# A change to a kernel

A Trainium2 kernel in Tile. Each change is traced through the code before it is run; then its result is given, and at the end why.

## The inputs

From the reference program:

~~~python
D_MODEL = 1024
BATCH = 1
SEQ = 1024
DEPTH = 1
CHUNK = 64
CONV_DIM = D_MODEL // 2
CONV_WIDTH = 31
N_HEADS = 8
HEAD_DIM = 64
ATT_DIM = N_HEADS * HEAD_DIM
QBLOCK = 128
D_FF = ((8 * D_MODEL + 3 * 256 - 1) // (3 * 256)) * 256
EPS = 1e-6
IN_COLS = 2 * CONV_DIM + 3 * ATT_DIM + 2 * D_MODEL
kernel_name = "hybrid_conformer_conv_stickbreaking_block"
_drawn_inputs = setup_inputs
def setup_inputs(seed: int = 0) -> dict:
    key = jax.random.key(seed)
    ks = jax.random.split(key, 20)
    f32 = jnp.float32
    def w(k, shape, fan_in):
        return jax.random.normal(k, shape, f32) * (fan_in ** -0.5)
    def gain(k, n):
        return 1.0 + 0.05 * jax.random.normal(k, (n,), f32)
    def bias(k, n):
        return 0.02 * jax.random.normal(k, (n,), f32)
    return {
        'x': jax.random.normal(ks[0], (BATCH, SEQ, D_MODEL), f32),
        'norm_mix_pre': gain(ks[1], D_MODEL),
        'w_in': w(ks[2], (D_MODEL, IN_COLS), D_MODEL),
        'conv_dw_w': w(ks[3], (CONV_WIDTH, CONV_DIM), CONV_WIDTH),
        'conv_dw_b': bias(ks[4], CONV_DIM),
        'conv_ln_g': gain(ks[5], CONV_DIM),
        'conv_ln_b': bias(ks[6], CONV_DIM),
        'w_conv_branch': w(ks[7], (CONV_DIM, D_MODEL), CONV_DIM),
        'b_conv_branch': bias(ks[8], D_MODEL),
        'w_att_branch': w(ks[9], (ATT_DIM, D_MODEL), ATT_DIM),
        'w_out': w(ks[10], (D_MODEL, D_MODEL), D_MODEL),
        'norm_mix_post': gain(ks[11], D_MODEL),
        'norm_ffn_pre': gain(ks[12], D_MODEL),
        'w_ffn_up': w(ks[13], (D_MODEL, 2 * D_FF), D_MODEL),
        'w_ffn_down': w(ks[14], (D_FF, D_MODEL), D_FF),
        'norm_ffn_post': gain(ks[15], D_MODEL),
    }
def setup_inputs(seed=0):
    import zlib
    import numpy as np
    out = dict(_drawn_inputs(seed))
    spreads = {}
    factors = {'conv_ln_b': 4.867, 'b_conv_branch': 3.19}
    for name, (base, spread) in spreads.items():
        noise = np.random.default_rng([zlib.crc32(name.encode()), seed]).standard_normal(out[name].shape)
        drawn = base * np.exp(spread * noise) if base else spread * noise
        out[name] = __import__('jax').numpy.asarray(drawn.astype(out[name].dtype))
    for name, factor in factors.items():
        out[name] = (out[name] * factor).astype(out[name].dtype)
    return out
~~~

## The kernel

This version passes the check below. Parts that the changes do not touch are left out, as marked.

~~~python
from contextlib import ExitStack
import concourse.bass as bass
import concourse.tile as tile
from concourse import mybir
from concourse._compat import with_exitstack
F32 = mybir.dt.float32
F32R = mybir.dt.float32r
BF16 = mybir.dt.bfloat16
AF = mybir.ActivationFunctionType
ALU = mybir.AluOpType
PSUM = bass.MemoryType.PSUM
DRAM = bass.MemoryType.DRAM
P = 128
S = 1024
D = 1024
NT = S // P
NK = D // P
HALF = 512
CONV_W = 31
NCB = 4
# ... lines 21 to 27 stand in the diff
QSCALE = 0.125
ROOT = 1.0 / 32.0
VG, VF, VLG, VLB, VDB, VBB = 0, 8, 16, 20, 24, 28
NVEC = 36
@with_exitstack
def layer_kernel(ctx, tc, x, vecs, dww, gains, ident_d, mask_d, wv, wi, wbr, wo, wu, wd, out):
    nc = tc.nc
    PE, V, A, G, SP = nc.tensor, nc.vector, nc.scalar, nc.gpsimd, nc.sync
    def pool(name, bufs=1, **kw):
        return tc.tile_pool(name=name, bufs=bufs, reuse_waits="tile", **kw)
    const = ctx.enter_context(pool("const"))
    smp = ctx.enter_context(pool("smp"))
    wst = ctx.enter_context(pool("wst"))
    big_ctx = ExitStack()
    big = big_ctx.enter_context(pool("big"))
    work_ctx = ExitStack()
    work = work_ctx.enter_context(pool("work"))
    drp = ctx.enter_context(tc.tile_pool(name="drp", bufs=1, space=DRAM))
    x1d = drp.tile([S, D], F32, name="x1d")
# ... lines 47 to 51 left out
    hH = big.tile([P, NK, S], F32R, name="hH")
    hL = big.tile([P, NK, S], F32R, name="hL")
    def load_w(src, pl=None, bufs=2, n=1024, sub=None):
        pl = pl or wst
        raw = wst.tile([P, 1024], F32, name="wraw", tag="wraw", bufs=2)[:, 0:n]
        SP.dma_start(out=raw, in_=src)
        wh = pl.tile([P, n], F32R, name="wh", tag="wh", bufs=bufs)
        wl = pl.tile([P, n], F32R, name="wl", tag="wl", bufs=bufs)
        A.activation(out=wh, in_=raw, func=AF.Copy)
        (sub or G).tensor_tensor(out=wl, in0=raw, in1=wh.bitcast(F32), op=ALU.subtract)
        return wh, wl
    def mm3(ps, steps, first=True, last=True):
        n = len(steps)
        for j, (lh, ll, rh, rl) in enumerate(steps):
            PE.matmul(ps, lhsT=lh, rhs=rh, start=(first and j == 0), stop=False)
            PE.matmul(ps, lhsT=lh, rhs=rl, start=False, stop=False)
        for j, (lh, ll, rh, rl) in enumerate(steps):
            PE.matmul(ps, lhsT=ll, rhs=rh, start=False, stop=(last and j == n - 1))
    def dense_T(w, c, ps, rhs=None, nk=NK):
        wh, wl = w
        cs = slice(c * HALF, (c + 1) * HALF)
        steps = []
# ... lines 74 to 78 left out
    def w4(nm):
        return work.tile([P, S + 32], F32, name=nm, tag="w4", bufs=3)
    def small(nm, n=1):
# ... lines 82 to 89 left out
        G.tensor_tensor(out=r, in0=v, in1=mhalf if n == 1 else mhalf.broadcast_to([P, n]), op=ALU.pow)
        return r
    def transpose_split(psp, tag, src, tb):
        for half in range(2):
            tp = psp.tile([P, 4, P], F32, name="tp", tag=tag)
# ... lines 95 to 108 left out
    def v_block(ws, tb):
        ps = psd.tile([P, HALF], F32, name="psv", tag="d")
        steps = []
        for k in range(NK):
            wh, wl = ws[k // 4]
# ... lines 114 to 121 left out
        src = ps[:, 0:256].rearrange("p (h d) -> p h d", d=64)
        A.activation(out=v[:, :, 0:64], in_=src, func=AF.Copy)
        V.tensor_tensor(out=v[:, :, 64:128], in0=src, in1=v[:, :, 0:64].bitcast(F32), op=ALU.subtract)
        return v
    vts = []
    with pool("prep") as pp:
# ... lines 128 to 133 left out
        def fetch(tb):
            xts[tb] = w4("xt")[:, 0:D]
            for cs in parts_of(tb):
                SP.dma_start(out=xts[tb][:, cs], in_=x[tb * P:(tb + 1) * P, cs])
            if tb == 0:
                SP.dma_start(out=ident, in_=ident_d)
                SP.dma_start(out=gpre, in_=gains[0:1, :].broadcast_to([P, D]))
        def pre(tb):
            if tb > 1:
                fetch(tb)
            xt = xts[tb]
            parts = parts_of(tb)
            junk = pp.tile([P, D], BF16, name="junk", tag="junk", bufs=1)
            sst = small("sst", 2)
# ... lines 148 to 156 left out
        wvt.append(load_w(wv[0, 0], pp, sub=V))
        pre(1)
        wvt.append(load_w(wv[0, 1], pp, sub=V))
        for tb in range(1, NT):
            if tb + 1 < NT:
                pre(tb + 1)
            transpose_split(psz, "z", xts[tb], tb)
            vts.append(v_block(wvt, tb - 1))
        vts.append(v_block(wvt, NT - 1))
    SP.dma_start(out=mask, in_=mask_d)
    SP.dma_start(out=vec, in_=vecs)
    SP.dma_start(out=dw, in_=dww)
    ap_ = att_ctx.enter_context(pool("attp"))
    att_raw = [arp.tile([P, S], F32, name=f"ar{p}", tag="ar", bufs=4) for p in range(4)]
    qfix = []
    for n in range(2):
        q = ap_.tile([P, HALF + 4], F32, name=f"qf{n}", tag=f"qf{n}")
        G.memset(q[:, HALF:HALF + 1], 1.0)
        qfix.append(q)
    qturn = [0]
    def k_tiles():
        return [ap_.tile([P, S], F32R, name="kst", tag="kq", bufs=6) for _ in range(2)]
    def k_chunk(w, ks, c):
        cs = slice(c * HALF, (c + 1) * HALF)
        ps = psd.tile([P, HALF], F32, name="psk", tag="d")
        dense_T(w, c, ps)
        for par in range(2):
            t = ks[par]
            r = slice(par * 64, par * 64 + 64)
            o = slice(64 - par * 64, 128 - par * 64)
            A.activation(out=t[r, cs], in_=ps[r, :], func=AF.Copy)
            V.tensor_tensor(out=t[o, cs], in0=ps[r, :], in1=t[r, cs].bitcast(F32), op=ALU.subtract)
    def q_tiles():
        return [ap_.tile([P, S], F32R, name="qh", tag="kq", bufs=6) for _ in range(2)], ap_.tile([P, S], F32R, name="ql", tag="ql", bufs=2)
    def q_chunk(w, qs, c):
        cs = slice(c * HALF, (c + 1) * HALF)
        ps = psd.tile([P, HALF], F32, name="psq", tag="d")
        dense_T(w, c, ps)
        qh, ql = qs
        for par in range(2):
            th = qh[par]
            r = slice(par * 64, par * 64 + 64)
# ... lines 199 to 205 stand in the diff
        r = slice(par * 64, par * 64 + 64)
        ts_ = slice(i * P, (i + 1) * P)
        nn = max(n, 256)
# ... lines 209 to 215 stand in the diff
        q = qfix[qturn[0] % len(qfix)]
        qturn[0] += 1
        R = ap_.tile([P, HALF + 8], F32, name="R", tag="R", bufs=RBUFS)
        A.activation(out=q[:, 0:n], in_=z[:, 0:n], func=AF.Sigmoid, scale=-1.0)
        A.activation(out=sg[:, 0:n], in_=z[:, 0:n], func=AF.Sigmoid)
        if diag:
            d = q[:, 0:n][:, ::-1]
            V.tensor_tensor_scan(out=R[:, 3:3 + n][:, ::-1], data0=d, data1=d, initial=1.0, op0=ALU.mult, op1=ALU.bypass)
            G.memset(R[:, 3 + n:4 + n], 0.0)
            V.tensor_tensor(out=R[:, 4:3 + n], in0=sg[:, 0:n - 1], in1=R[:, 4:3 + n], op=ALU.mult)
        else:
            d = q[:, 1:n + 1][:, ::-1]
            V.tensor_tensor_scan(out=R[:, 4:4 + n][:, ::-1], data0=d, data1=d, initial=carry, op0=ALU.mult, op1=ALU.bypass)
            G.tensor_tensor(out=R[:, 4:4 + n], in0=sg[:, 0:n], in1=R[:, 4:4 + n], op=ALU.mult)
        return R
    def rows_of(h, m, qk):
        rows = []
        for ii in range(2):
            i = 2 * m + ii
            n_all = (i + 1) * P
            if n_all > HALF:
                r1 = chunk(h % 2, qk, i, 1, n_all - HALF, True, None)
                r0 = chunk(h % 2, qk, i, 0, HALF, False, r1[:, 3:4])
                rows.append((r0, r1))
            else:
                rows.append((chunk(h % 2, qk, i, 0, n_all, True, None), None))
# ... lines 242 to 246 left out
    def av_step(h, m, b, aH, aL, vt):
# ... lines 248 to 251 left out
        for jj in range(2):
            j = 2 * b + jj
            PE.matmul(av, lhsT=vt[j][:, hh, :], rhs=aH[:, jj, :], start=(j == 0), stop=False)
            PE.matmul(av, lhsT=vt[j][:, hh, :], rhs=aL[:, jj, :], start=False, stop=(j == 2 * m + 1))
        if m % 2 == 1 and b == m:
            cs = slice((m // 2) * HALF, (m // 2 + 1) * HALF)
            o = slice((h % 2) * 64, (h % 2) * 64 + 64)
            tmp = ap_.tile([64, HALF], F32, name="avt", tag="avt", bufs=1)
            A.activation(out=tmp, in_=avs[0][64:128, :], func=AF.Copy)
            dst = att_raw[h // 2][o, cs].rearrange("p (u i q) -> p u i q", i=2, q=P)
            for ii in range(2):
                V.tensor_tensor(out=dst[:, :, ii, :], in0=halves(avs[0][0:64, :])[:, :, 1 - ii, :], in1=halves(tmp)[:, :, 1 - ii, :], op=ALU.add)
# ... lines 264 to 266 left out
    def weigh(h, m, rows, vt, mid=None):
        for b in range(m + 1):
            tp = pst.tile([P, 2, 2, P], F32, name="tpa", tag="tp")
            n = 3 if b == m else 4
            for jj in range(2):
                j = 2 * b + jj
                for ii in range(2):
                    if jj == 0 or ii == 1 or b < m:
                        src = rows[ii][j // 4]
                        o = 4 + (j % 4) * P
                        PE.transpose(out=tp[:, jj, 1 - ii, :], in_=src[:, o:o + P], identity=ident)
            aH = ap_.tile([P, 2, 256], F32R, name="aH", tag="aH", bufs=ABUFS)
            aL = ap_.tile([P, 2, 256], F32R, name="aL", tag="aL", bufs=ABUFS)
            flat = [t.rearrange("p a b -> p (a b)") for t in (aH, aL)]
            tpf = tp.rearrange("p a b c -> p (a b c)")[:, 0:n * P]
            A.activation(out=flat[0][:, 0:n * P], in_=tpf, func=AF.Copy)
            V.tensor_tensor(out=flat[1][:, 0:n * P], in0=tpf, in1=flat[0][:, 0:n * P].bitcast(F32), op=ALU.subtract)
            if n == 3:
                for t in flat:
                    G.memset(t[:, n * P:4 * P].bitcast(F32), 0.0)
            pend.append((h, m, b, aH, aL, vt))
            drain(1)
            if mid and b == 1:
                mid()
    fills = {}
    def at(idx, fn, *args):
        fills.setdefault(idx, []).append((fn, args))
    wts, pairs = {}, {}
    def load_pair(pr, what):
        wts[what] = load_w(wi[(12 if what == "k" else 8) + pr])
        if what == "k":
# ... lines 298 to 304 stand in the diff
        wts[f"v{kk}"] = load_w(wv[1, kk])
    def v2_block(tb):
        vts2.append(v_block([wts["v0"], wts["v1"]], tb))
    us = []
    def load_glu(cb, what):
        wts[what] = load_w(wi[{"g": 4, "a": 0, "t": 28}[what] + cb])
        if what == "g":
            u = w4("u")
            G.memset(u[:, 0:CONV_W - 1], 0.0)
            us.append(u)
    def glu_chunk(cb, what, c, bank):
        ps = bank("psg")
        dense_T(wts[what], c, ps)
        dst = us[cb][:, CONV_W - 1 + c * HALF:CONV_W - 1 + (c + 1) * HALF]
        if what == "g":
            A.activation(out=dst, in_=ps, func=AF.Sigmoid)
        else:
            V.tensor_tensor(out=dst, in0=ps, in1=dst, op=ALU.mult)
    def bank_d(nm):
        return psd.tile([P, HALF], F32, name=nm, tag="d")
# ... lines 325 to 331 left out
    for pr, (l0, l1, c0, c1, c2, c3) in ((1, (2, 3, 4, 6, 8, 9)), (2, (10, 11, 12, 13, 14, 15)), (3, (19, 20, 21, 23, 24, 25))):
        at(l0, load_pair, pr, "k")
        at(l1, load_pair, pr, "q")
        at(c0, pair_chunk, pr, "k", 0)
        at(c1, pair_chunk, pr, "q", 0)
        at(c2, pair_chunk, pr, "k", 1)
        at(c3, pair_chunk, pr, "q", 1)
# ... lines 339 to 341 left out
    for tb in range(NT):
# ... lines 343 to 357 left out
    for idx in range(4 * NH + 1):
# ... lines 359 to 364 left out
        if prev:
            mid = (lambda: glu_chunk(1, "a", 1, bank_d)) if cur is None else None
# ... lines 367 to 371 left out
    def bank(nm):
        return ps8.tile([P, HALF], F32, name=nm, tag="d")
    with pool("mix") as mp:
# ... lines 375 to 384 left out
        def dw_ops(cb):
# ... lines 386 to 388 left out
            def first():
# ... lines 390 to 397 left out
            ops = [(first, ())]
# ... lines 399 to 412 left out
        def att_split(pr):
            th = mp.tile([P, S], F32R, name="attH", tag="hl", bufs=8)
# ... lines 415 to 435 left out
        order = [("t", 0), ("t", 1), ("g", 2), ("a", 2), ("t", 2), ("g", 3), ("a", 3), ("t", 3), ("t", 4), ("t", 5), ("t", 6), ("t", 7)] + [("c", d) for d in range(NK)]
# ... lines 437 to 450 left out
        for pr in range(4):
# ... lines 452 to 455 left out
        for kind, j in order:
# ... lines 457 to 461 left out
            if kind == "t":
                w2 = next_branch()
                mg = mp.tile([P, S], F32, name="mg", tag="mg", bufs=8)
                for c in range(2):
                    cs = slice(c * HALF, (c + 1) * HALF)
# ... lines 467 to 496 left out
        for c in range(2):
            cs = slice(c * HALF, (c + 1) * HALF)
# ... lines 499 to 502 left out
        for cb in range(NCB):
            for c in range(2):
                cs = slice(c * HALF, (c + 1) * HALF)
# ... lines 506 to 511 left out
        V.tensor_tensor(out=sqs[3], in0=sqs[2], in1=sqs[3], op=ALU.add)
        V.tensor_tensor(out=sqs[3], in0=sqs[1], in1=sqs[3], op=ALU.add)
# ... lines 514 to 516 left out
        for tb in range(NT):
# ... lines 518 to 522 left out
        for cb in range(NCB):
            for c in range(2):
                cs = slice(c * HALF, (c + 1) * HALF)
# ... lines 526 to 530 left out
            V.tensor_tensor(out=sy, in0=accs[cb], in1=sy, op=ALU.mult)
            th = mp.tile([P, S], F32R, name="yH", tag="hl", bufs=8)
            tl = mp.tile([P, S], F32R, name="yL", tag="hl", bufs=8)
            A.activation(out=th, in_=sy, func=AF.Copy)
            V.tensor_tensor(out=tl, in0=sy, in1=th.bitcast(F32), op=ALU.subtract)
            yHL.append((th, tl))
        def conv_out(d):
            w2 = next_branch()
            for c in range(2):
                cs = slice(c * HALF, (c + 1) * HALF)
                pb = bank("pb")
                dense_T(w2, c, pb, yHL, 4)
                sgt = gates[d][c]
                V.scalar_tensor_tensor(out=sgt, in0=pb, scalar=vec[:, VBB + d:VBB + d + 1], in1=sgt, op0=ALU.add, op1=ALU.mult)
                V.tensor_tensor(out=merged[d][:, cs], in0=merged[d][:, cs], in1=sgt, op=ALU.add)
        def merge_split(d):
            for c in range(2):
                cs = slice(c * HALF, (c + 1) * HALF)
                A.activation(out=hH[:, d, cs], in_=merged[d][:, cs], func=AF.Copy)
                V.tensor_tensor(out=hL[:, d, cs], in0=merged[d][:, cs], in1=hH[:, d, cs].bitcast(F32), op=ALU.subtract)
# ... lines 551 to 554 left out
            gate_half(d, 1)
        for d in range(NK):
            conv_out(d)
            if d + ahead < NK:
                gate_half(d + ahead, 0)
                gate_half(d + ahead, 1)
                if d + ahead == NK - 1:
                    for k in range(2):
                        wos.append(load_w(wo[k]))
                    for dd in range(d + 1):
                        merge_split(dd)
            else:
                merge_split(d)
    mix_ctx.close()
    tctx = ExitStack()
# ... lines 570 to 578 stand in the diff
        tsl, es = slice(tb * P, (tb + 1) * P), slice(e * HALF, (e + 1) * HALF)
        for d in ds:
            PE.matmul(pb, lhsT=hH[:, d, tsl], rhs=wos[d][0][:, es], start=(d == 0), stop=False)
            PE.matmul(pb, lhsT=hL[:, d, tsl], rhs=wos[d][0][:, es], start=False, stop=False)
            PE.matmul(pb, lhsT=hH[:, d, tsl], rhs=wos[d][1][:, es], start=False, stop=(d == NK - 1))
# ... lines 584 to 589 stand in the diff
        pos_[tb] = [bank("po"), bank("po")]
    for d in range(NK):
        for tb in range(2):
            for e in range(2):
                out_steps(tb, e, [d], pos_[tb][e])
    normed = {}
    def post(tb):
        tsl = slice(tb * P, (tb + 1) * P)
        xt = op_.tile([P, D], F32, name="xr", tag="xr", bufs=3)
        SP.dma_start(out=xt, in_=x[tsl, :])
        sst = small("sst", 2)
        x1 = w4("x1")[:, 0:D]
        for e in range(2):
            es = slice(e * HALF, (e + 1) * HALF)
            A.activation(out=x1[:, es], in_=pos_[tb][e], func=AF.Square, scale=ROOT, accum_out=sst[:, e:e + 1])
        r = power_of(sst[:, 0:1], 1, sst[:, 1:2])
        for e in range(2):
            es = slice(e * HALF, (e + 1) * HALF)
            V.scalar_tensor_tensor(out=x1[:, es], in0=pos_[tb][e], scalar=r, in1=gpost[:, es], op0=ALU.mult, op1=ALU.mult)
        V.tensor_tensor(out=x1, in0=x1, in1=xt, op=ALU.add)
        SP.dma_start(out=x1d[tsl, :], in_=x1)
        ssq = small("ssq")
        A.activation(out=xt, in_=x1, func=AF.Square, scale=ROOT, accum_out=ssq)
        r2 = power_of(ssq)
        V.scalar_tensor_tensor(out=xt, in0=x1, scalar=r2, in1=gffn, op0=ALU.mult, op1=ALU.mult)
        normed[tb] = xt
    FIRST, LATER = slice(0, HALF), slice(HALF, S)
    B11 = (hH[:, 0:4, FIRST], hL[:, 0:4, FIRST])
    B21 = (hH[:, 4:8, FIRST], hL[:, 4:8, FIRST])
# ... lines 619 to 624 stand in the diff
            k = half * 4 + kk
            ins = PE.transpose(out=tp[:, kk, :], in_=normed[tb][:, k * P:(k + 1) * P], identity=ident)
            if pin[0]:
                tc.keep_in_program_order(ins)
        return tp
    pin = [False]
    def operands(tb):
        ps = slice((tb % 4) * P, (tb % 4) * P + P)
        def at_(t):
            return [o[:, :, ps] for o in t]
        def as_f32(t):
            return t.bitcast(F32)
        if tb < 4:
            for half, t in ((0, B11), (1, B21)):
                tp = flip(tb, half)
                h, l = at_(t)
# ... lines 641 to 678 stand in the diff
        wl = pl.tile([P, n], F32R, name="wl", tag=f"{tag}l", bufs=bufs)
        A.activation(out=wh, in_=src, func=AF.Copy)
        (low or G).tensor_tensor(out=wl, in0=src, in1=wh.bitcast(F32), op=ALU.subtract)
        return wh, wl
    def prep_a(f):
        raws[f] = [wst.tile([P, 1024], F32, name="rg", tag="wraw", bufs=2)]
        SP.dma_start(out=raws[f][0], in_=wu[f])
        w = split(raws[f][0], wst)
# ... lines 687 to 709 stand in the diff
        raws[f].append(fp.tile([P, 1024], F32, name="ru", tag="ru", bufs=2))
        SP.dma_start(out=raws[f][1], in_=wu[f + NFB])
    def prep_b(f):
        rg, ru = raws[f]
        s12 = fp.tile([P, 1024], F32, name="s12", tag="s", bufs=2)
        s1, s2 = s12[:, 0:HALF], s12[:, HALF:1024]
        V.tensor_tensor(out=s1, in0=ru[:, 0:HALF], in1=ru[:, HALF:1024], op=ALU.add)
        V.tensor_tensor(out=s2, in0=s1, in1=rg[:, 0:HALF], op=ALU.subtract)
        w = split(s12, fp)
        ops[f][5], ops[f][6] = (w, 0), (w, HALF)
        s34 = fp.tile([P, 1024], F32, name="s34", tag="s", bufs=2)
        V.tensor_tensor(out=s34[:, 0:HALF], in0=rg[:, 0:HALF], in1=ru[:, 0:HALF], op=ALU.subtract)
        V.tensor_tensor(out=s34[:, HALF:1024], in0=rg[:, HALF:1024], in1=s2, op=ALU.subtract)
        w = split(s34, fp)
        ops[f][7], ops[f][3] = (w, 0), (w, HALF)
    def prep_c(f):
        ops[f][4] = (split(raws[f][1][:, HALF:1024], fp, HALF, tag="c", bufs=1), 0)
    OPERAND = {1: B11, 2: B21, 3: B22, 4: T4, 5: T1, 6: T2, 7: T3}
# ... lines 728 to 742 stand in the diff
            early[f] = [bank("m1")]
            product(f, 1, early[f][0])
        if len(early[f]) == 1:
            early[f].append(bank("m2"))
            product(f, 2, early[f][1])
# ... lines 748 to 754 stand in the diff
        product(f, 6, p6)
        V.tensor_tensor(out=u2, in0=p6, in1=u2, op=ALU.add)
        mid(0)
        p5 = bank("m5")
        product(f, 5, p5)
        mid(1)
        p7 = bank("m7")
# ... lines 762 to 787 stand in the diff
        else:
            (a11, a21), (a12, a22) = quads[0], quads[1]
            keep(2, a12)
            keep(4, a22)
            s = {i: half_tile(f"sa{i}", "a", 8) for i in (5, 6, 7, 3)}
            G.tensor_tensor(out=s[5], in0=a21, in1=a22, op=ALU.add)
            G.tensor_tensor(out=s[7], in0=a11, in1=a21, op=ALU.subtract)
            G.tensor_tensor(out=s[6], in0=s[5], in1=a11, op=ALU.subtract)
            G.tensor_tensor(out=s[3], in0=a12, in1=s[6], op=ALU.subtract)
# ... lines 797 to 884 stand in the diff
                V.tensor_tensor(out=u2[p], in0=ps, in1=u2[p], op=ALU.add)
            elif i == 7:
                V.tensor_tensor(out=u3[p], in0=ps, in1=u2[p], op=ALU.add)
                G.tensor_tensor(out=u2[p], in0=u2[p], in1=c22[p], op=ALU.add)
                G.tensor_tensor(out=c22[p], in0=u3[p], in1=c22[p], op=ALU.add)
# ... lines 890 to 937 stand in the diff
            if n + AHEAD + 2 < N:
# ... lines 939 to 954 stand in the diff
    from concourse.bass_utils import run_bass_kernel_spmd
    g = {k: np.asarray(v) for k, v in inputs.items()}
    def blocks(w, n):
        kk = w.shape[0] // P
        return np.ascontiguousarray(w.reshape(kk, P, n, P).transpose(2, 1, 0, 3)).reshape(n, P, kk * P)
    def cols(v):
        return v.reshape(-1, P).T
    w_in = g["w_in"]
    vecs = np.concatenate([cols(g[n]) for n in ("norm_mix_pre", "norm_ffn_pre", "conv_ln_g", "conv_ln_b", "conv_dw_b", "b_conv_branch")], axis=1)
    dww = g["conv_dw_w"].T.reshape(NCB, P, CONV_W).transpose(1, 0, 2)
    gains = np.stack([g[n] for n in ("norm_mix_pre", "norm_mix_post", "norm_ffn_pre", "norm_ffn_post")])
    wv = w_in[:, 2048:2560].reshape(2, 4, P, 2, 256).transpose(3, 0, 2, 1, 4).reshape(2, 2, P, 1024)
    idx = np.arange(P)
    mask = np.where(idx[None, :] >= idx[:, None], MASKED, 0.0)
    arrays = {
        "x": g["x"].reshape(S, D),
# ... lines 971 to 978 left out
        "wo": g["w_out"].reshape(NK, P, D),
        "wu": blocks(g["w_ffn_up"], 2 * NFB),
        "wd": g["w_ffn_down"].reshape(NFB // 2, 2, P, 2, HALF).transpose(1, 3, 2, 0, 4).reshape(4, P, NFB // 2 * HALF),
# ... lines 982 to 984 left out
    for name, a in arrays.items():
        a = np.ascontiguousarray(a)
        in_map[f"in_{name}"] = a
        args.append(nc.dram_tensor(f"in_{name}", a.shape, mybir.dt.from_np(a.dtype), kind="ExternalInput").ap())
    args.append(nc.dram_tensor("out_0", (S, D), F32, kind="ExternalOutput").ap())
# ... lines 990 to 992 left out
    return r.results[0]["out_0"].reshape(1, S, D)
~~~

## The check

Each version is built for the chip and then run in the instruction-level simulator with its race detector on. The run must end, and the outputs must be finite and agree with the reference within bounds. A version can fail by a data race, a semaphore race, a deadlock, NaN or inf, wrong values, a read of memory that it has not written, or a refusal by the build. The simulator fills memory that was never written with NaN and refuses most reads of bytes that still belong to an earlier tile. Tile gives a tile its slot at its first write; tiles of one tag take their slots in the order in which the code first writes them, while other ready work may be reordered; a deadlock over slots is found when the kernel is built. The race detector takes semaphore waits and drains, with what follows from them, as order. Queue order serves between TensorE's matmuls and transposes, except in the row-tile case below; on another engine it does not order a compute instruction's write after an earlier compute instruction's read, whatever the distance. It also counts as data races, when nothing orders them, two engines on one PSUM bank and 32-partition quadrant, reads included; two matmuls from different row tiles of one tiling mode into one bank and quadrant; and two Pool instructions in which different Q7 cores both read or both write the same 16 partitions, the cores being counted from each operand's start partition. A wait on an engine's compute instruction covers its earlier compute instructions. Most reads of SBUF or PSUM bytes last written under another tensor's name are refused, padding included.

## Change 1, to the kernel above

~~~diff
--- before.py
+++ after.py
@@ -21,7 +21,7 @@
 NH = 8
 NFB = 22
 RBUFS = 6
-ABUFS = 4
+ABUFS = 3
 SGT = 8
 EPS = 1e-6
 MASKED = -1e30
@@ -199,7 +199,7 @@
             o = slice(64 - par * 64, 128 - par * 64)
             A.activation(out=th[r, cs], in_=ps[r, :], func=AF.Copy, scale=QSCALE)
             SP.dma_start(out=th[o, cs].bitcast(F32), in_=th[r, cs].bitcast(F32))
-            V.scalar_tensor_tensor(out=ql[r, cs], in0=ps[r, :], scalar=QSCALE, in1=th[r, cs].bitcast(F32), op0=ALU.mult, op1=ALU.subtract)
+            V.scalar_tensor_tensor(out=ql[par][r, cs], in0=ps[r, :], scalar=QSCALE, in1=th[r, cs].bitcast(F32), op0=ALU.mult, op1=ALU.subtract)
     def chunk(par, qk, i, c, n, diag, carry):
         ks, (qhs, ql) = qk
         kst, qh = ks[par], qhs[par]
@@ -209,7 +209,7 @@
         z = psz.tile([P, HALF], F32, name="z", tag="z")
         cs = slice(c * HALF, c * HALF + nn)
         PE.matmul(z[:, 0:nn], lhsT=qh[:, ts_], rhs=kst[:, cs], start=True, stop=False)
-        PE.matmul(z[:, 0:nn], lhsT=ql[r, ts_], rhs=kst[r, cs], start=False, stop=True)
+        PE.matmul(z[:, 0:nn], lhsT=ql[par][:, ts_], rhs=kst[:, cs], start=False, stop=True)
         if diag:
             V.tensor_tensor(out=z[:, n - P:n], in0=z[:, n - P:n], in1=mask, op=ALU.add)
         sg = ap_.tile([P, HALF], F32, name="sg", tag="sg", bufs=3)
@@ -298,7 +298,10 @@
             pairs[pr] = ([ap_.tile([P, S], F32R, name="kst", tag=f"k{j}", bufs=1 + j) for j in range(2)], None)
         else:
             qh = [ap_.tile([P, S], F32R, name="qh", tag=f"q{j}", bufs=1 + j) for j in range(2)]
-            pairs[pr] = (pairs[pr][0], (qh, ap_.tile([P, S], F32R, name="ql", tag="ql", bufs=2)))
+            ql = [ap_.tile([P, S], F32R, name="ql", tag=f"ql{j}", bufs=1 + j) for j in range(2)]
+            for j in range(2):
+                G.memset(ql[j][64 - j * 64:128 - j * 64, :].bitcast(F32), 0.0)
+            pairs[pr] = (pairs[pr][0], (qh, ql))
     def pair_chunk(pr, what, c):
         (k_chunk if what == "k" else q_chunk)(wts[what], pairs[pr][what == "q"], c)
     def load_v2(kk):
@@ -570,9 +573,7 @@
     t2 = tctx.enter_context(pool("t2p", side="right")).tile([P, 2, 4, HALF], F32R, name="t2")
     op_ctx = ExitStack()
     op_ = op_ctx.enter_context(pool("outp"))
-    gpost = op_.tile([P, D], F32, name="gpost")
-    gffn = op_.tile([P, D], F32, name="gffn")
-    leadw = [op_.tile([P, HALF], F32R, name=n) for n in ("leadh", "leadl")]
+    t3 = tctx.enter_context(pool("t3p", side="right")).tile([P, 2, 4, HALF], F32R, name="t3")
     def load_o(k):
         wos.append(load_w(wo[k], op_, bufs=6))
     def out_steps(tb, e, ds, pb):
@@ -584,6 +585,8 @@
     pos_ = {}
     for k in range(2, NK):
         load_o(k)
+    gpost = op_.tile([P, D], F32, name="gpost")
+    gffn = op_.tile([P, D], F32, name="gffn")
     SP.dma_start(out=gpost, in_=gains[1:2, :].broadcast_to([P, D]))
     SP.dma_start(out=gffn, in_=gains[2:3, :].broadcast_to([P, D]))
     for tb in range(2):
@@ -619,6 +622,7 @@
     T1 = (hH[:, 0:4, LATER], hL[:, 0:4, LATER])
     B22 = (hH[:, 4:8, LATER], hL[:, 4:8, LATER])
     T2 = (t2[:, 0], t2[:, 1])
+    T3 = (t3[:, 0], t3[:, 1])
     def flip(tb, half):
         tp = bank("tp").rearrange("p (k q) -> p k q", q=P)
         for kk in range(4):
@@ -641,38 +645,38 @@
                 A.activation(out=h, in_=tp, func=AF.Copy)
                 V.tensor_tensor(out=l, in0=tp, in1=as_f32(h), op=ALU.subtract)
             return
-        b11, b22, t1, t2 = map(at_, (B11, B22, T1, T2))
-        sums = [op_.tile([P, 4, P], F32, name=n, tag="sum", bufs=4) for n in ("sum1", "sum2")]
+        b11, b22, t1, t2, t3 = map(at_, (B11, B22, T1, T2, T3))
+        s12 = w4("sums")[:, 0:D].rearrange("p (s k q) -> p s k q", k=4, q=P)
+        s1, s2 = s12[:, 0], s12[:, 1]
+        s3 = op_.tile([P, 4, P], F32, name="sum3", tag="sum3", bufs=1)
         tp = flip(tb, 0)
-        V.tensor_tensor(out=sums[0], in0=tp, in1=as_f32(b11[0]), op=ALU.subtract)
-        G.tensor_tensor(out=sums[0], in0=sums[0], in1=as_f32(b11[1]), op=ALU.subtract)
+        V.tensor_tensor(out=s1, in0=tp, in1=as_f32(b11[0]), op=ALU.subtract)
+        A.activation(out=s3, in_=tp, func=AF.Copy)
+        V.tensor_tensor(out=s1, in0=s1, in1=as_f32(b11[1]), op=ALU.subtract)
         tp = flip(tb, 1)
         A.activation(out=b22[0], in_=tp, func=AF.Copy)
-        V.tensor_tensor(out=sums[1], in0=tp, in1=sums[0], op=ALU.subtract)
+        V.tensor_tensor(out=s2, in0=tp, in1=s1, op=ALU.subtract)
         V.tensor_tensor(out=b22[1], in0=tp, in1=as_f32(b22[0]), op=ALU.subtract)
-        for (h, l), src, eng in ((t2, sums[1], V), (t1, sums[0], G)):
+        V.tensor_tensor(out=s3, in0=tp, in1=s3, op=ALU.subtract)
+        for (h, l), src, eng in ((t2, s2, V), (t1, s1, G), (t3, s3, G)):
             A.activation(out=h, in_=src, func=AF.Copy)
             eng.tensor_tensor(out=l, in0=src, in1=as_f32(h), op=ALU.subtract)
     def prod(ps, w, c0, t, first=True, last=True):
         mm3(ps, [(w[0][:, c0 + k * P:c0 + (k + 1) * P], w[1][:, c0 + k * P:c0 + (k + 1) * P], t[0][:, k, :], t[1][:, k, :]) for k in range(4)], first, last)
     for tb in range(2):
         post(tb)
-    leadraw = None
     for tb in range(2, NT):
         pos_[tb] = [bank("po"), bank("po")]
-        for e in range(2):
-            out_steps(tb, e, range(NK), pos_[tb][e])
+        if tb < NT - 1:
+            for e in range(2):
+                out_steps(tb, e, range(NK), pos_[tb][e])
+        else:
+            for d in range(NK):
+                for e in range(2):
+                    out_steps(tb, e, [d], pos_[tb][e])
         operands(tb - 2)
         post(tb)
-        if tb == 4:
-            leadraw = w4("leadr")[:, 0:HALF]
-            SP.dma_start(out=leadraw, in_=wu[0, :, 0:HALF])
-            A.activation(out=leadw[0], in_=leadraw, func=AF.Copy)
-            G.tensor_tensor(out=leadw[1], in0=leadraw, in1=leadw[0].bitcast(F32), op=ALU.subtract)
     early = {}
-    early[0] = [bank("m1")]
-    prod(early[0][0], leadw, 0, B11)
-    operands(NT - 2)
     raws, ops = {}, {}
     def split(src, pl, n=1024, low=None, tag="w", bufs=2):
         wh = pl.tile([P, n], F32R, name="wh", tag=f"{tag}h", bufs=bufs)
@@ -687,23 +691,46 @@
         ops[f] = {1: (w, 0), 2: (w, HALF)}
     prep_a(0)
     prep_a(1)
-    early[0].append(bank("m2"))
+    early[0] = [bank("m1"), bank("m2")]
+    prod(early[0][0], *ops[0][1], B11)
+    operands(NT - 2)
     prod(early[0][1], *ops[0][2], B21)
-    early[1] = [bank("m1"), bank("m2")]
-    prod(early[1][0], *ops[1][1], B11)
-    prod(early[1][1], *ops[1][2], B21)
+    for f in (1,):
+        early[f] = [bank("m1"), bank("m2")]
+        prod(early[f][0], *ops[f][1], B11)
+        prod(early[f][1], *ops[f][2], B21)
     pin[0] = True
     operands(NT - 1)
     op_ctx.close()
     work_ctx.close()
-    t34 = tctx.enter_context(pool("t34p", side="right")).tile([P, 2, 2, 4, HALF], F32R, name="t34")
-    T3, T4 = [(t34[:, n, 0], t34[:, n, 1]) for n in range(2)]
+    NG = NFB // 2
+    t4 = tctx.enter_context(pool("t4p", side="right")).tile([P, 2, 4, HALF], F32R, name="t4")
+    T4 = (t4[:, 0], t4[:, 1])
     up_ctx = ExitStack()
     fp = up_ctx.enter_context(pool("upp"))
-    NG = NFB // 2
+    for tag, w, n in (("ru", 1024, 2), ("s", 1024, 2)):
+        fp.tile([P, w], F32, name=f"{tag}0", tag=tag, bufs=n)
+    sums = [drp.tile([P, S], F32, name=f"wsum{i}_{j}") for i in (4, 5, 6, 7) for j in range((NG + 1) // 2)]
+    late = []
+    def flush():
+        for to, src in late:
+            SP.dma_start(out=to, in_=src)
+        late.clear()
+    def weight_sums(f):
+        g, o = f // 2, (f % 2) * 256
+        q = fp.tile([P, 4, 256], F32, name="q", tag="q", bufs=1)
+        for r in range(4):
+            SP.dma_start(out=q[:, r, :], in_=wd[r, :, g * HALF + o:g * HALF + o + 256])
+        V.tensor_tensor(out=q[:, 0, :], in0=q[:, 1, :], in1=q[:, 0, :], op=ALU.subtract)
+        V.tensor_tensor(out=q[:, 1, :], in0=q[:, 3, :], in1=q[:, 1, :], op=ALU.subtract)
+        V.tensor_tensor(out=q[:, 3, :], in0=q[:, 3, :], in1=q[:, 0, :], op=ALU.subtract)
+        V.tensor_tensor(out=q[:, 2, :], in0=q[:, 3, :], in1=q[:, 2, :], op=ALU.subtract)
+        to = slice((g % 2) * HALF + o, (g % 2) * HALF + o + 256)
+        for i, r in ((5, 0), (7, 1), (6, 3), (4, 2)):
+            late.append((sums[(i - 4) * ((NG + 1) // 2) + g // 2][:, to], q[:, r, :]))
     acts = [[drp.tile([P, S], F32, name=f"act{i}_{j}") for j in range((NG + 1) // 2)] for i in range(7)]
     def ev(nm):
-        return fp.tile([P, HALF], F32, name=nm, tag="ev", bufs=4)
+        return fp.tile([P, HALF], F32, name=nm, tag="ev", bufs=3)
     def half_tile(nm, tag, bufs):
         return fp.tile([P, HALF], F32, name=nm, tag=tag, bufs=bufs)
     def fetch_up(f):
@@ -728,15 +755,15 @@
     def product(f, i, ps, first=True, last=True):
         w, c0 = ops[f][i]
         prod(ps, w, c0, OPERAND[i], first, last)
-    def difference(to, t):
+    def make_t4():
         for k in range(4):
             tmp = fp.tile([P, 1024], F32, name="tmp", tag="s", bufs=2)
             da, db = tmp[:, 0:HALF], tmp[:, HALF:1024]
-            V.tensor_tensor(out=da, in0=T2[0][:, k, :].bitcast(F32), in1=t[0][:, k, :].bitcast(F32), op=ALU.subtract)
-            G.tensor_tensor(out=db, in0=T2[1][:, k, :].bitcast(F32), in1=t[1][:, k, :].bitcast(F32), op=ALU.subtract)
+            V.tensor_tensor(out=da, in0=T2[0][:, k, :].bitcast(F32), in1=B21[0][:, k, :].bitcast(F32), op=ALU.subtract)
+            G.tensor_tensor(out=db, in0=T2[1][:, k, :].bitcast(F32), in1=B21[1][:, k, :].bitcast(F32), op=ALU.subtract)
             V.tensor_tensor(out=da, in0=da, in1=db, op=ALU.add)
-            A.activation(out=to[0][:, k, :], in_=da, func=AF.Copy)
-            G.tensor_tensor(out=to[1][:, k, :], in0=da, in1=to[0][:, k, :].bitcast(F32), op=ALU.subtract)
+            A.activation(out=T4[0][:, k, :], in_=da, func=AF.Copy)
+            V.tensor_tensor(out=T4[1][:, k, :], in0=da, in1=T4[0][:, k, :].bitcast(F32), op=ALU.subtract)
     quads = {}
     def up(f, mid):
         if f not in early:
@@ -748,7 +775,7 @@
         p1, p2 = early[f]
         u2 = ev("u2")
         A.activation(out=u2, in_=p1, func=AF.Copy)
-        gate1 = half_tile("c11", "c", 4)
+        gate1 = half_tile("c11", "c", 3)
         V.tensor_tensor(out=gate1, in0=p2, in1=u2, op=ALU.add)
         A.activation(out=gate1, in_=gate1, func=AF.Silu)
         p6 = bank("m6")
@@ -762,26 +789,26 @@
         product(f, 7, p7)
         u3 = ev("u3")
         V.tensor_tensor(out=u3, in0=p7, in1=u2, op=ALU.add)
-        up2 = half_tile("c22", "c", 4)
+        up2 = half_tile("c22", "c", 3)
         V.tensor_tensor(out=up2, in0=p5, in1=u3, op=ALU.add)
         V.tensor_tensor(out=u2, in0=p5, in1=u2, op=ALU.add)
+        p3 = bank("m3")
+        product(f, 3, p3)
+        gate2 = half_tile("c12", "c", 3)
+        V.tensor_tensor(out=gate2, in0=p3, in1=u2, op=ALU.add)
+        A.activation(out=gate2, in_=gate2, func=AF.Silu)
+        a2 = half_tile("a2", "a", 8)
+        V.tensor_tensor(out=a2, in0=up2, in1=gate2, op=ALU.mult)
+        mid(2)
         p4 = bank("m4")
         product(f, 4, p4)
         a1 = half_tile("a1", "a", 8)
         V.tensor_tensor(out=a1, in0=u3, in1=p4, op=ALU.subtract)
         V.tensor_tensor(out=a1, in0=a1, in1=gate1, op=ALU.mult)
-        p3 = bank("m3")
-        product(f, 3, p3)
-        mid(2)
-        gate2 = half_tile("c12", "c", 4)
-        V.tensor_tensor(out=gate2, in0=p3, in1=u2, op=ALU.add)
-        A.activation(out=gate2, in_=gate2, func=AF.Silu)
-        a2 = half_tile("a2", "a", 8)
-        V.tensor_tensor(out=a2, in0=up2, in1=gate2, op=ALU.mult)
         g = f // 2
         gs = slice((g % 2) * HALF, (g % 2) * HALF + HALF)
         def keep(i, t):
-            SP.dma_start(out=acts[i - 1][g // 2][:, gs], in_=t)
+            late.append((acts[i - 1][g // 2][:, gs], t))
         quads[f % 2] = (a1, a2)
         if f % 2 == 0:
             keep(1, a1)
@@ -797,88 +824,109 @@
             for i in (5, 7, 6, 3):
                 keep(i, s[i])
     fetch_up(0)
+    prep_b(0)
+    prep_c(0)
+    make_t4()
     fetch_up(1)
-    prep_b(0)
-    difference(T3, B11)
-    prep_c(0)
-    difference(T4, B21)
     for f in range(NFB):
         def mid(n, f=f):
-            if f + 1 >= NFB:
-                return
             if n == 0:
-                if f + 1 > 1:
+                flush()
+                if 1 < f + 1 < NFB:
                     prep_a(f + 1)
+                if 1 < f + 1 < NFB:
                     fetch_up(f + 1)
             elif n == 1:
-                pass
-            else:
+                weight_sums(f)
+            elif f + 1 < NFB:
                 prep_b(f + 1)
                 prep_c(f + 1)
         up(f, mid)
+    flush()
     up_ctx.close()
     tctx.close()
     big_ctx.close()
-    resl = ctx.enter_context(pool("resl"))
-    resr = ctx.enter_context(pool("resr", side="right"))
-    left = [resl.tile([P, HALF], F32, name=f"resl{n}") for n in range(32)]
-    right = [resr.tile([P, HALF], F32, name=f"resr{n}") for n in range(24)]
-    units = left[0::2] + right[16:24] + right[0:8] + left[1:8:2] + left[17:24:2] + right[8:16]
-    Q = {q: units[n * NG:(n + 1) * NG] for n, q in enumerate(("11", "21", "12", "22"))}
-    QROW = {"11": 0, "12": 1, "21": 2, "22": 3}
+    tctx, big_ctx = ExitStack(), ExitStack()
+    NSETS = 6
+    sr = tctx.enter_context(pool("setr", side="right"))
     with pool("downp") as dp:
+        sets = [wst, sr] + [dp] * (NSETS - 2)
+        def of_set(n, nm, dt, tag):
+            pl = sets[n % NSETS]
+            if pl is dp:
+                tag = f"{tag}{n % NSETS}"
+            return pl.tile([P, 1024], dt, name=nm, tag=tag, bufs=2)
+        steps = [list(range(g, min(g + 2, NG))) for g in range(0, NG, 2)]
+        BASE = {1: 0, 2: 2, 3: 3}
+        order = [1, 2, 5, 6, 7, 4, 3]
+        work_list = [(i, gs) for i in order for gs in steps]
+        made = {}
+        def fetch(n):
+            i, gs = work_list[n]
+            w = len(gs) * HALF
+            ra, rb = [of_set(n, nm, F32, "wraw")[:, 0:w] for nm in ("ra", "rb")]
+            if i in BASE:
+                SP.dma_start(out=rb, in_=wd[BASE[i], :, gs[0] * HALF:gs[0] * HALF + w])
+            else:
+                SP.dma_start(out=rb, in_=sums[(i - 4) * len(steps) + gs[0] // 2][:, 0:w])
+            SP.dma_start(out=ra, in_=acts[i - 1][gs[0] // 2][:, 0:w])
+            made[n] = (ra, rb)
+        def ready(n):
+            both = []
+            for src, eng in zip(made[n], (G, V)):
+                w = src.shape[1]
+                h, l = of_set(n, "wh", F32R, "wh")[:, 0:w], of_set(n, "wl", F32R, "wl")[:, 0:w]
+                A.activation(out=h, in_=src, func=AF.Copy)
+                eng.tensor_tensor(out=l, in0=src, in1=h.bitcast(F32), op=ALU.subtract)
+                both.append((h, l))
+            made[n] = both
+        def cell(n, p, ps):
+            i, gs = work_list[n]
+            (ah, al), (bh, bl) = made[n]
+            todo = []
+            for j, g in enumerate(gs):
+                o = j * HALF
+                cs, ns = slice(o + p * P, o + (p + 1) * P), slice(o, o + HALF)
+                todo.append((ah[:, cs], al[:, cs], bh[:, ns], bl[:, ns]))
+            mm3(ps, todo, first=gs[0] == 0, last=gs[-1] == NG - 1)
+        N = len(work_list)
+        AHEAD = 3
+        with tc.high_priority(400):
+            for n in range(2):
+                fetch(n)
+        for n in range(2, AHEAD + 2):
+            fetch(n)
+        for n in range(AHEAD):
+            ready(n)
         gpo = dp.tile([P, D], F32, name="gpo")
         SP.dma_start(out=gpo, in_=gains[3:4, :].broadcast_to([P, D]))
         def four(nm):
             return [dp.tile([P, HALF], F32, name=f"{nm}{p}") for p in range(4)]
-        u2, c11 = four("du2"), four("dc11")
-        u3, c22 = left[9:16:2], left[25:32:2]
+        u2, u3, c11, c22 = four("du2"), four("du3"), four("dc11"), four("dc22")
         c12, c21 = u2, u3
-        steps = [list(range(g, min(g + 2, NG))) for g in range(0, NG, 2)]
-        pend_q = {}
-        def load_q(q, gs):
-            for g in gs:
-                SP.dma_start(out=Q[q][g], in_=wd[QROW[q], :, g * HALF:(g + 1) * HALF])
-        SOURCE = {1: "11", 2: "21", 5: "11", 6: "11", 7: "12", 4: "11", 3: "22"}
-        NEEDS = {1: "11", 2: "21", 5: "12", 6: "22"}
-        def weights(i, gs, pl):
-            for g in gs:
-                t = Q[SOURCE[i]][g]
-                if i == 5:
-                    V.tensor_tensor(out=t, in0=Q["12"][g], in1=t, op=ALU.subtract)
-                elif i == 6:
-                    V.tensor_tensor(out=t, in0=Q["22"][g], in1=t, op=ALU.subtract)
-                elif i == 7:
-                    V.tensor_tensor(out=t, in0=Q["22"][g], in1=t, op=ALU.subtract)
-                elif i == 4:
-                    V.tensor_tensor(out=t, in0=t, in1=Q["21"][g], op=ALU.subtract)
-            wh = pl.tile([P, 1024], F32R, name="wh", tag="wh", bufs=2)
-            wl = pl.tile([P, 1024], F32R, name="wl", tag="wl", bufs=2)
-            for n, g in enumerate(gs):
-                ns = slice(n * HALF, (n + 1) * HALF)
-                A.activation(out=wh[:, ns], in_=Q[SOURCE[i]][g], func=AF.Copy)
-                V.tensor_tensor(out=wl[:, ns], in0=Q[SOURCE[i]][g], in1=wh[:, ns].bitcast(F32), op=ALU.subtract)
-            return wh, wl
-        def squares(row, half, src, sst):
+        sst1 = [dp.tile([P, 2], F32, name=f"ss1{p}") for p in range(4)]
+        def square(half, src, sst):
             junk = dp.tile([P, HALF], BF16, name="junk", tag="junk", bufs=1)
             A.activation(out=junk, in_=src, func=AF.Square, scale=ROOT, accum_out=sst[:, half:half + 1])
-        def finish(tb, parts, sst, eng):
-            tsl = slice(tb * P, (tb + 1) * P)
+        def gained(e, t, eng):
+            eng.tensor_tensor(out=t, in0=t, in1=gpo[:, e * HALF:(e + 1) * HALF], op=ALU.mult)
+        def x1_of(tb):
             xt = dp.tile([P, D], F32, name="x1r", tag="x1r", bufs=2)
-            SP.dma_start(out=xt, in_=x1d[tsl, :])
+            SP.dma_start(out=xt, in_=x1d[tb * P:(tb + 1) * P, :])
+            return xt
+        def finish(tb, parts, sst, xt):
             r = power_of(sst[:, 0:1], 1, sst[:, 1:2])
             for e in range(2):
                 es = slice(e * HALF, (e + 1) * HALF)
-                V.scalar_tensor_tensor(out=parts[e], in0=parts[e], scalar=r, in1=gpo[:, es], op0=ALU.mult, op1=ALU.mult)
-                eng.tensor_tensor(out=parts[e], in0=parts[e], in1=xt[:, es], op=ALU.add)
-                SP.dma_start(out=out[tsl, es], in_=parts[e])
-        sst1 = [dp.tile([P, 2], F32, name=f"ss1{p}") for p in range(4)]
+                V.scalar_tensor_tensor(out=parts[e], in0=parts[e], scalar=r, in1=xt[:, es], op0=ALU.mult, op1=ALU.add)
+                SP.dma_start(out=out[tb * P:(tb + 1) * P, es], in_=parts[e])
         def evacuate(i, p, ps):
             if i == 1:
                 A.activation(out=u2[p], in_=ps, func=AF.Copy)
             elif i == 2:
                 V.tensor_tensor(out=c11[p], in0=ps, in1=u2[p], op=ALU.add)
-                squares(p, 0, c11[p], sst1[p])
+                square(0, c11[p], sst1[p])
+                gained(0, c11[p], G)
             elif i == 5:
                 A.activation(out=c22[p], in_=ps, func=AF.Copy)
             elif i == 6:
@@ -890,48 +938,18 @@
             elif i == 4:
                 V.tensor_tensor(out=c21[p], in0=u3[p], in1=ps, op=ALU.subtract)
                 sst = small("ss2", 2)
-                squares(p + 4, 0, c21[p], sst)
-                squares(p + 4, 1, c22[p], sst)
-                finish(p + 4, (c21[p], c22[p]), sst, G)
+                square(0, c21[p], sst)
+                square(1, c22[p], sst)
+                gained(0, c21[p], V)
+                gained(1, c22[p], G)
+                finish(p + 4, (c21[p], c22[p]), sst, x1_of(p + 4))
             else:
+                xt = x1_of(p)
                 V.tensor_tensor(out=c12[p], in0=ps, in1=u2[p], op=ALU.add)
-                squares(p, 1, c12[p], sst1[p])
-                finish(p, (c11[p], c12[p]), sst1[p], G if p < 2 else V)
-        order = [1, 2, 5, 6, 7, 4, 3]
-        work_list = [(i, gs) for i in order for gs in steps]
-        made = {}
-        def fetch(n):
-            i, gs = work_list[n]
-            if i in NEEDS:
-                load_q(NEEDS[i], gs)
-            a = (wst, dp)[n % 2].tile([P, 1024], F32, name="ra", tag="wraw", bufs=2)[:, 0:len(gs) * HALF]
-            SP.dma_start(out=a, in_=acts[i - 1][gs[0] // 2][:, 0:len(gs) * HALF])
-            made[n] = a
-        def ready(n):
-            i, gs = work_list[n]
-            pl = (wst, dp)[n % 2]
-            wh = pl.tile([P, 1024], F32R, name="wh", tag="wh", bufs=2)[:, 0:len(gs) * HALF]
-            wl = pl.tile([P, 1024], F32R, name="wl", tag="wl", bufs=2)[:, 0:len(gs) * HALF]
-            A.activation(out=wh, in_=made[n], func=AF.Copy)
-            G.tensor_tensor(out=wl, in0=made[n], in1=wh.bitcast(F32), op=ALU.subtract)
-            made[n] = ((wh, wl), weights(i, gs, pl))
-        def cell(n, p, ps):
-            i, gs = work_list[n]
-            (ah, al), (bh, bl) = made[n]
-            todo = []
-            for j, g in enumerate(gs):
-                o = j * HALF
-                cs, ns = slice(o + p * P, o + (p + 1) * P), slice(o, o + HALF)
-                todo.append((ah[:, cs], al[:, cs], bh[:, ns], bl[:, ns]))
-            mm3(ps, todo, first=gs[0] == 0, last=gs[-1] == NG - 1)
-        N = len(work_list)
-        AHEAD = 1
-        for n in range(AHEAD + 2):
-            fetch(n)
-        for n in range(AHEAD):
-            ready(n)
-        LATE = 2
-        banks = {}
+                square(1, c12[p], sst1[p])
+                gained(1, c12[p], V)
+                finish(p, (c11[p], c12[p]), sst1[p], xt)
+        banks = []
         for n, (i, gs) in enumerate(work_list):
             if gs[0] == 0:
                 banks = [bank("md") for _ in range(4)]
@@ -939,16 +957,18 @@
                 fetch(n + AHEAD + 2)
             if n + AHEAD < N:
                 ready(n + AHEAD)
-            if n >= N - LATE:
+            if i == order[-1]:
                 continue
             for p in range(4):
                 cell(n, p, banks[p])
                 if gs[-1] == NG - 1:
                     evacuate(i, p, banks[p])
         for p in range(4):
-            for n in range(N - LATE, N):
+            for n in range(N - len(steps), N):
                 cell(n, p, banks[p])
-            evacuate(3, p, banks[p])
+            evacuate(order[-1], p, banks[p])
+    tctx.close()
+    big_ctx.close()
 def kernel(**inputs):
     import numpy as np
     import concourse.bacc as bacc
~~~

### Trace

1. Hunks, in order.
- `ABUFS` 4→3: slots of tags aH and aL.
- `q_chunk` and `chunk`: `ql` becomes a pair indexed by `par`; the second matmul takes all 128 rows.
- `load_pair`: tags ql0 (1 slot) and ql1 (2 slots), with a Pool memset of the unused half.
- outp: `t3` on the right side, gains allocated later, lead weights gone.
- `operands`: T3 made from `s3`; sums move to tag w4.
- tb=7: projection steps interleaved. `early[0]` comes from `prep_a(0)`.
- upp: pool `t4`, tag q, DRAM `sums`, deferred `late` stores; ev and c drop to 3 slots.
- `up`: product 3 and `mid(2)` now precede product 4.
- downp: six operand sets, AHEAD=3, weight sums read from DRAM, gain multiplied in early.

2. Values of `ql`. For par=0 the written rows are 0:64, and the memset of `ql[j][64 - j * 64:128 - j * 64, :]` covers 64:128. For par=1 it is 64:128 and 0:64. All rows have a writer. `kst` holds kh on r and kl on o; zero times kl adds 0, so the product remains ql·kh. Columns not yet written by chunk 1 are not read, since i<4 uses only chunk 0. Both operands sit on 128 rows, so the former 64-row tile is gone.

3. Are all users of `ql` pairs? `q_tiles` still returns one tile. The printed `load_pair` builds pairs 1 to 3 with lists. Pair 0's call lies in omitted lines, so it is not judged.

4. Slot ql0 has one buffer. `load_pair(1,"q")` sits at index 3, where head 0 may still read the old ql0. The memset waits for those PE reads. They do not depend on the memset, so the scheduler can place them first. Pair 2 at index 11 is alike; pair 3 at 20 comes after head 4 (16–19). No cycle.

5. Pool cores. The memset of `ql[0][64:128]` starts at partition 64, while the `wl` subtraction just before it writes from partition 0. Counted from operand starts, core 0 writes 64–79 in one and core 4 in the other. No printed line puts a wait between them, and the bytes differ. The order therefore rests on whatever waits Tile generates. The Trainium skill's GPSIMD page says consecutive Pool instructions are no barrier between cores, but its measured hazard is a read of bytes that a different core wrote. Here no Pool instruction reads ql. The item stays open as the main risk.

6. Attention space: aH and aL lose 2×2 KiB and ql gains 4 KiB, net zero. `drain(1)` leaves one pending pair, which fits three slots.

7. Strassen inputs. s1 = tp0−b11; s2 = tp1−s1; s3 = tp1−tp0. The old T3 was T2−B11 = tp1−tp0, so it is equal. `make_t4` gives T2−B21, as before. tb=4 writes columns 0:128 of t3 and tb=7 writes 384:512, so t3 is full. The Pool subtractions read only SBUF; PSUM `tp` goes to V and A. `s12` is 1024 columns viewed as 2×4×128.

8. outp space: 64 (hH, hL) + 24 (wst) + 12.4 (w4) + 32 (t2, t3) + 70 (48 weights, 8 gains, 12 xr, 2 sum3) = 202.4 KiB. upp: 64+24+48, plus ru 8, s 8, q 4, ev 6, c 6, ch/cl 4, a 16, wh/wl 16, which is 204 KiB. The earlier upp was also 204: q's +4 equals the −2−2 of ev and c. With the same const and smp it fits as before.

9. Banks: m1(0), two tp, m2(0), m1(1), m2(1), two tp. Four stay held and the tp banks free themselves. B11 and B21 are complete after operands(3), before the first `prod`.

10. `mid(2)` before product 4: `prep_c(f+1)` writes tags ch and cl, which have one slot held by `ops[f][4]`. Does this lock? Product(f,4) reads the old tile and needs only T4 and a bank. It does not depend on the new split, so PE runs it, the slot is released, and the A write follows. `prep_b(f+1)` needs the slots of 5/6 and 7/3, whose products 6, 5, 7 and 3 are already issued. No cycle.

11. Deferred stores. Tag a: f=0 and f=1 write 4+4 = 8 tiles in all, no more than its slots, and f=2 flushes at `mid(0)` before the first a2 write. q(0), filled at `mid(1)`, is stored by the flush at f=1 `mid(0)`, before q(1). At f=21 `mid(1)` still runs and the final `flush()` stores everything. Tag c: gate1, up2 and gate2 fill three slots and all end within the same f. The tiles `ru0` and `s0` are never written, so they take no slot.

12. Weight sums. q0=B12−B11 (5), q1=B22−B12 (7), q3=B22−q0 (6), q2=q3−B21 (4). These match the removed `weights`. Index (i−4)·6+g//2 agrees with the reader's `len(steps)`=6. For g=10, f=20 and 21 write columns 0:512, and the reader takes 512. Bases 0, 2 and 3 select B11, B21 and B22.

13. Down sets, N=42. Trip 0 fetches 5 and readies 3. Trip 20 fetches 25 (set 1, last used by 19, already readied) and readies 23 (set 5, last used by 17, cells done). The last product defers n=36..41 on sets 0..5, all distinct. ready(41) at trip 38 reuses set 5 after cell 35. Four banks per product leave four for the next.

14. Down space: dp is 96+4+32+1+8 = 141 KiB, plus 24+24 = 189 KiB, well under. The high-priority fetches read DRAM tensors whose stores Tile tracks.

15. Finish. `square` reads c11 before `gained` overwrites it, a WAR that Tile orders. Column halves are 0 for c11 and c21, 1 for c12 and c22. u2 and u3 get their last updates at i=7, then i=4 takes c21 and i=3 takes c12. The result (c·gain)·r+x equals the old form up to rounding.

16. Weighing: arithmetic, slots, space and first writes all close. The riskiest new access whose bytes are covered is the full-row read `ql[par][:, ts_]`, closed by the memset in `load_pair`. The possible failure is step 5, a Pool core conflict reported as a race if Tile adds no wait; next would be a slot deadlock from step 4 or 10. The forecast is a pass, with that reservation.

Verdict before the run: it passes the check (chance of passing: 66 in 100).

### Result

The version passed the check. It also gave the right result on a Trainium2 chip.

## Why change 1 passed

A near version deadlocked:

~~~text
DeadlockException: Deadlock detected!
Tile rg_6572 (needed by I-6573, InstDMACopy from kernel.py::689) is waiting for a slot of tag 'wraw' of pool 'wst' (bufs=2); all of that tag's slots are held by rg_6509, rg_6515.
If the tiles on a line above must be live at the same time, raise bufs= for their tag or give some of them another tag.
  line 1011, in kernel: with tile.TileContext(nc) as tc:
~~~

From that version to this one:

~~~diff
--- before.py
+++ after.py
@@ -696,6 +696,5 @@
     operands(NT - 2)
     prod(early[0][1], *ops[0][2], B21)
-    prep_a(2)
-    for f in (1, 2):
+    for f in (1,):
         early[f] = [bank("m1"), bank("m2")]
         prod(early[f][0], *ops[f][1], B11)
@@ -834,5 +833,5 @@
             if n == 0:
                 flush()
-                if 2 < f + 1 < NFB:
+                if 1 < f + 1 < NFB:
                     prep_a(f + 1)
                 if 1 < f + 1 < NFB:
~~~

The tightest place is tag `wraw` of pool `wst`, with two slots. `prep_a(0)` and `prep_a(1)` fill both with `rg` tiles. Each stays live past its own split, because `prep_b(f)` reads `rg[:, 0:HALF]` and more.

`prep_b` writes tiles of `upp`, a pool that the code opens only after `operands(NT - 1)`, `op_ctx.close()` and `work_ctx.close()`. The near version called `prep_a(2)` before all of these. Its third `rg` needs a slot that only a later `prep_b` can free. The message says this: `rg_6572` waits on `wraw` (bufs=2), held by `rg_6509` and `rg_6515`, likely the tiles of f=0 and f=1.

The loop likely closes through `for f in (1, 2)`. Its f=2 products need that third tile, and the transposes of `operands(NT - 1)`, held by `tc.keep_in_program_order(ins)`, come behind them. The message does not print this part.

In the passing version `for f in (1,):` needs two raw tiles. `if 1 < f + 1 < NFB:` puts `prep_a(2)` in `mid(0)` of f=0+1=1, after `prep_b(0)` before the loop has read the first tile. The two-slot limit comes from code and message. The build ended the near version, so it has no chip run.

The trace in hindsight. The forecast was right. The deciding place was never tested: step 9 counts banks around the early products and step 10 follows the operand tags of `prep_b` and `prep_c`, but no step follows `wraw`, where two `rg` tiles outlive `prep_a`. Step 16 ranks slot deadlocks from steps 4 and 10 and leaves this one out. Recounting gives the same figures: 202.4 and 204 KiB, 8 `a` tiles written by the end of f=1, N=42, and 189 KiB in the down phase. The pass settles the Pool doubt of step 5 for this build, and the build settles the slot doubts of steps 4 and 10. Step 3 left pair 0 to unseen lines, and step 5 rested on waits that Tile generates.

To carry over. When a load is moved ahead of a pool's opening, count the live tiles of its tag up to their last reader, including readers that write into the later pool, and compare with `bufs`.
